# A change to a kernel

A Trainium2 kernel in raw Bass. Each change is traced through the code before it is run; then its result is given, and at the end why.

## The inputs

From the reference program:

~~~python
D_MODEL = 1024
BATCH = 1
SEQ = 512
DEPTH = 2
CHUNK = 64
MEM_LEN = 256
N_MIXERS = 2
N_A = (DEPTH + 1) // 2
N_B = DEPTH // 2
D_LRU = D_MODEL // 2
LRU_BLOCKS = 8
LRU_BLK = D_LRU // LRU_BLOCKS
CONV_WIDTH = 4
LRU_C = 8.0
FOX_HEADS = 8
FOX_HD = 64
FOX_WIDTH = FOX_HEADS * FOX_HD
Q_BLOCK = 128
XA_HEADS = 4
XA_HD = 128
XA_WIDTH = XA_HEADS * XA_HD
D_FF = 4 * D_MODEL
EPS = 1e-6
NEG_INF = -1e30
D_RWKV = D_MODEL // 2
HEAD_SIZE = 64
N_HEADS = D_RWKV // HEAD_SIZE
D_DECAY_LORA = max(32, int(round(1.8 * D_MODEL ** 0.5 / 32)) * 32)
D_AAA_LORA = max(32, int(round(1.8 * D_MODEL ** 0.5 / 32)) * 32)
D_MV_LORA = max(32, int(round(0.7 * D_MODEL ** 0.5 / 32)) * 32)
D_GATE_LORA = max(32, int(round(0.6 * D_MODEL ** 0.8 / 32)) * 32)
D_POOL = D_MODEL // 2
POOL_WINDOWS = (2, 4, 8, 16)
N_POOL_GROUPS = len(POOL_WINDOWS)
POOL_GROUP = D_POOL // N_POOL_GROUPS
D_FF_2 = ((8 * D_MODEL // 3 + 255) // 256) * 256
N_IN = N_SHIFT + D_POOL + 2 * D_MODEL
def setup_inputs(seed=0):
    out = dict(first_inputs(seed))
    for name, value in second_inputs(seed + 1).items():
        if name != "x":
            out[name + "_2"] = value
    return out
def setup_inputs(seed=0):
    import zlib
    import numpy as np
    out = dict(_drawn_inputs(seed))
    spreads = {}
    factors = {'norm_mem': 8.0,
     'xa_q_gain': 8.0,
     'xa_k_gain': 8.0,
     'b_rgate': 8.0,
     'b_igate': 8.0,
     'fox_q_gain': 8.0,
     'fox_k_gain': 8.0,
     'norm1_g_2': 3.423,
     'v_down_2': 5.148,
     'mu_v_2': 8.0,
     'w_up_2': 8.0,
     'a0_2': 8.0,
     'a_up_2': 3.713,
     'v0_2': 41.435,
     'v_up_2': 5.525,
     'k_k_2': 35.336,
     'k_a_2': 5.481,
     'r_k_2': 2.855,
     'lnx_g_2': 7.761,
     'lnx_b_2': 64.0,
     'pool_scale_2': 5.754,
     'norm2_g_2': 7.276}
    for name, (base, spread) in spreads.items():
        noise = np.random.default_rng([zlib.crc32(name.encode()), seed]).standard_normal(out[name].shape)
        drawn = base * np.exp(spread * noise) if base else spread * noise
        out[name] = __import__('jax').numpy.asarray(drawn.astype(out[name].dtype))
    for name, factor in factors.items():
        out[name] = (out[name] * factor).astype(out[name].dtype)
    return out
~~~

## The kernel

This version passes the check below. Parts that the changes do not touch are left out, as marked.

~~~python
from contextlib import ExitStack
import concourse.bass as bass
from concourse import mybir
F32 = mybir.dt.float32
F32R = mybir.dt.float32r
ALU = mybir.AluOpType
ACT = mybir.ActivationFunctionType
AX = mybir.AxisListType
P = 128
D = 1024
T = 512
KT = D // P
# ... lines 13 to 18 left out
HD = 64
XA_H = 4
CH = 64
# ... lines 22 to 33 left out
WIDE = SLAB + FOX_H
# ... lines 35 to 51 left out
    tiles = [
        [("norm_mix", 16), ("norm_mem", 16), ("norm_mlp", 16), ("conv_w", 16), ("conv_b", 4), ("b_rgate", 4),
         ("b_igate", 4), ("lru_lambda", 4), ("xa_q_gain", 2), ("xa_k_gain", 2), ("fox_q_gain", 1),
         ("fox_k_gain", 1), ("c_2", 8), ("final_g_2", 8), ("norm1_g_2", 16)],
        [("norm2_g_2", 16), ("w0_2", 8), ("a0_2", 8), ("v0_2", 4), ("k_k_2", 8), ("k_a_2", 8), ("r_k_2", 8),
         ("lnx_g_2", 8), ("lnx_b_2", 8), ("pool_scale_2", 8), ("mu_shift_2", 30),
# ... lines 58 to 60 left out
    at = {}
    for i, tile in enumerate(tiles):
        row = 0
# ... lines 64 to 68 left out
class Plan:
# ... lines 70 to 74 left out
        self.bank, self.turn = [], []
        self.ring, self.at, self.uses, self.kept = list(range(BANKS)), 0, [0] * BANKS, None
# ... lines 77 to 79 left out
        self.kept, self.ring, self.at = ring[0], ring[1:], 0
    def give_bank(self):
        self.ring, self.at, self.kept = self.ring[self.at:] + self.ring[:self.at] + [self.kept], 0, None
    def add(self, *key, kept=False):
        assert key not in self.job, key
        if kept:
            b = self.kept
        else:
            b = self.ring[self.at]
            self.at = (self.at + 1) % len(self.ring)
        self.bank.append(b)
        self.turn.append(self.uses[b])
        self.uses[b] += 1
        self.job[key] = self.n
        self.n += 1
    def pair(self, *key):
        for i in range(2):
            self.add(*key, i)
# ... lines 98 to 109 left out
        self.add(name, l, s, b, kept=kept)
# ... lines 111 to 115 left out
        self.add(name, l, s, b, x, kept=kept)
# ... lines 117 to 138 left out
    def walk(self):
# ... lines 140 to 195 left out
        for l in range(2):
            for r in range(3) if l == 0 else ():
                self.add("mr", 1, r)
            self.add("ms", 4 + 2 * l)
# ... lines 200 to 219 left out
            self.pair("L", l, 0)
            self.pair("LT", l, 0)
            self.block("v2", l, 0, 1)
            for m in range(NT + 1):
                p = m - 1
# ... lines 225 to 231 stand in the diff
                    self.pair("Arb", l, p)
                    self.half_block("z", l, p // 2, p % 2, 0)
                    self.pair("S", l, p, 0)
                    self.half_block("z", l, p // 2, p % 2, 1)
                    self.pair("U", l, p)
                    self.pair("Y", l, p)
                    break
                for n in range(len(LEVELS)):
                    self.pair("LM", l, m, n)
                    self.pair("TR", l, m, n)
                    if m == 0 and n == 0:
# ... lines 243 to 248 stand in the diff
                        self.pair("WU", l, p)
                    if m and n == 1:
                        self.pair("NH", l, p)
                    if m and n == 2:
                        self.pair("Ark", l, p)
                        self.pair("Arb", l, p)
                    if m and n == 3:
                        self.pair("S", l, p, 1)
                        self.half_block("z", l, p // 2, p % 2, 0, kept=True)
                    if m == 0 and n == 4:
                        for t in range(4):
                            self.add("bon", l, t)
                    if n == 4:
                        for x in range(3):
# ... lines 263 to 269 stand in the diff
                        self.pair("U", l, p)
                    if m and n == 3:
                        self.pair("Y", l, p)
                    if n == 4:
                        self.add("tok", l, m, 3)
                        self.pair("Akk", l, m)
                if m + 1 < NT:
                    self.pair("L", l, m + 1)
                    self.pair("LT", l, m + 1)
                self.pair("AkkV", l, m)
                self.pair("TF", l, m)
# ... lines 281 to 320 left out
    def step(self, ins):
        self.mark(ins)
        self.settle()
    def settle(self):
        self.eng.wait_ge(self.sem, self.n)
def program(nc, d, out):
    plan = Plan()
    J = plan.job
    VEC = vector_rows()
    ctx = ExitStack()
    with ctx:
# ... lines 332 to 335 left out
        psum = ctx.enter_context(nc.psum_tensor("psum", [P, BANKS, 512], F32))
# ... lines 337 to 343 left out
        ident = sb("ident", [P, P])
# ... lines 345 to 348 left out
        sum_64 = sb("sum_64", [P, P])
# ... lines 350 to 358 left out
        incl = sb("incl", [P, P])
# ... lines 360 to 391 left out
        mo = sb("mo", [P, 2 * KT * T])
# ... lines 393 to 400 left out
        def carve(buf, off, *shape):
            n = 1
            for x in shape:
                n *= x
            assert off + n <= buf.shape[1], (off, shape)
            v = buf[:, off:off + n]
            names = "abcd"[:len(shape)]
            if len(shape) == 1:
                return v
            return v.rearrange(f"p ({' '.join(names)}) -> p {' '.join(names)}",
                               **{k: s for k, s in zip(names, shape)})
        B = 4 * T
# ... lines 413 to 454 left out
        x_sq = carve(mo, 0, 4, T)
        mem_part = [slice(4, 8), slice(0, 4)]
        memh, meml = ([x[:, part, :].rearrange("p a (b n) -> p (a b) n", b=2) for part in mem_part] for x in (mh, ml))
        kn, qn, x_sq1 = carve(mo, 0, 4, T), carve(mo, 2 * B, 4, T), carve(mo, 3 * B, 4, T)
        m_sq1, m_rs1 = carve(mo, B, 4, MEM), carve(mo, B + 4 * MEM, 4, MEM)
        R2, K2, A2, KK, BON = (carve(rest, (1 + i) * B, 4, T) for i in range(5))
# ... lines 461 to 463 left out
        HR = carve(rest, o + 2 * T + 4 * HD, T)
# ... lines 465 to 471 left out
        SG, C2, X1, X2 = (carve(mo, i * B, 4, T) for i in range(4))
        Q = 8 * P
        LT, MT, MM0, T1 = (carve(mo, i * T, 2, 4, CH) for i in range(4))
# ... lines 475 to 481 stand in the diff
        KhT = carve(mo, 7 * Q + T, T)
        HS = carve(mo, 7 * Q + T, 2, 4, HD)
        def ring_scratch(l):
            r = raw[:, 1 - plan.slab["g0", (l, 0), 0] % 2, :, :].rearrange("p k n -> p (k n)")
            wu = carve(r, 0, 8, P)
            return wu, wu[:, :, 0:HD], carve(r, Q, 4, P), [VU, carve(r, Q + T, T)]
        mixed = [K2[:, t, :] for t in range(4)] + [A2[:, t, :] for t in range(4)]
        Z = [K2[:, :, t * P:(t + 1) * P] for t in range(4)]
        pool_sum = carve(mo, 7 * Q, 2, T)
        o_val = carve(ho, 0, KT, T)
        o_tok = carve(mo, 0, NT, D)
        made = {}
        def S(name):
            if name not in made:
                made[name] = ctx.enter_context(nc.semaphore(name))
            return made[name]
# ... lines 498 to 518 left out
        def bank(job):
            return psum[:, plan.bank[job], :]
        def ready(eng, job, more=0):
            eng.wait_ge(written, job + 1 + more)
        def evacuated(eng, job, more=0):
            eng.wait_ge(bank_read[plan.bank[job]], plan.turn[job] + 1 + more)
# ... lines 525 to 542 left out
        def bc(m, n=4):
            return m.rearrange("p (a b) -> p a b", a=1).to_broadcast([P, n, m.shape[1]])
# ... lines 545 to 566 left out
        def _(sp):
# ... lines 568 to 570 left out
            for dst, src in vector_loads[0][1::2]:
                sp.dma_start(dst, src).then_inc(s_vec[0], 16)
            def cols(w):
                return w.rearrange("(k p) n -> p k n", p=P)
            def slab(g, src, K=KT, n=SLAB, more=0):
                if g >= 2:
                    sp.wait_ge(raw_used, g - 1 + more)
                dst = raw_wide[:, :, :] if n == WIDE else raw[:, g % 2, 0:K, 0:n]
                sp.dma_start(dst, src).then_inc(landed[g % 2], 16)
# ... lines 580 to 582 left out
            for l in range(2):
                if l == 0:
# ... lines 585 to 589 left out
                    for dst, src in vector_loads[1]:
                        sp.dma_start(dst, src).then_inc(s_vec[1], 16)
# ... lines 592 to 659 left out
        def _(pool):
# ... lines 661 to 687 left out
            q.step(pool.memset(keep[:, 0:T:CH], 0.0))
# ... lines 689 to 704 left out
            q.step(pool.tensor_tensor(ident2[:, :], ident[:, 0:HD], ident[:, HD:P], ALU.add))
            q.step(pool.affine_select(out=strict, in_=blockm[:, 6, :], compare_op=ALU.is_gt, fill=0.0, base=0,
                                      pattern=[[1, P]], channel_multiplier=-1))
# ... lines 708 to 713 stand in the diff
                q.step(pool.affine_select(out=lvl2[:, i, :], in_=lvl2[:, i, :], compare_op=ALU.is_gt, fill=0.0, base=0,
                                          pattern=[[-1, P]], channel_multiplier=1))
            pool.tensor_tensor(lvl[:, :, :], lvl2[:, :, 0:CH], lvl2[:, :, CH:P], ALU.add).then_inc(s_const, 1)
# ... lines 717 to 753 left out
            for l in range(2):
# ... lines 755 to 757 left out
                for t in range(4) if l else ():
                    s = slice(t * P, (t + 1) * P)
                    pool.dma_start(VU[value_rows(t), s], d["v_up_2"][0, :, s]).then_inc(s_lora, 16)
                pool.wait_ge(S("bonus_in"), 4 * l + 4)
                pool.tensor_tensor(K2, K2, C2, ALU.mult).then_inc(S("rows_decayed"), 1)
                pool.tensor_tensor(R2, R2, X1, ALU.mult).then_inc(S("rows_decayed"), 1)
# ... lines 764 to 769 stand in the diff
                    s = slice(t * P, (t + 1) * P)
# ... lines 771 to 774 left out
        def _(act):
# ... lines 776 to 790 left out
            def free(ins, job):
                ins.then_inc(bank_read[plan.bank[job]], 1)
# ... lines 793 to 843 left out
            def attention(name, l, units, base, parts, cols, o, between=None, fill=None):
                for i in range(units + STORE):
# ... lines 846 to 863 left out
                    if u >= 0:
                        j = J[name + "_o", l, u]
                        ready(act, j)
                        dst, src = o(u, bank(j))
                        act.activation(dst, src, ACT.Copy).then_inc(S("att_hi"), 1)
# ... lines 869 to 873 left out
            for dst, src in vector_loads[0][0::2]:
                act.dma_start(dst, src).then_inc(s_vec[0], 16)
# ... lines 876 to 894 left out
            for l in range(2):
# ... lines 896 to 982 left out
                else:
# ... lines 984 to 996 left out
                    def turned(name, dst, gain):
                        for t in range(4):
                            j = J[name, t]
                            ready(act, j)
                            act.activation(dst[:, t, :], bank(j), ACT.Copy, scale=gain).then_inc(S("turned_hi"), 1)
# ... lines 1002 to 1123 left out
            for l in range(2):
# ... lines 1125 to 1176 left out
                for b in range(2):
                    own_part("r2", 1, b, c0 + 2 + b, R2[:, 2 + b, :])
# ... lines 1179 to 1181 left out
                WU, NU, WT, VT = ring_scratch(l)
                def token_major(m, x, dst):
                    j = J["tok", l, m, x]
                    ready(act, j)
                    free(act.activation(dst, bank(j), ACT.Copy), j)
                def four(j):
                    return bank(j)[:, 0:4 * CH].rearrange("p (t n) -> p t n", t=4)
                def turned_left(m):
                    for i in range(2):
                        j = J["LT", l, m, i]
                        ready(act, j)
                        free(act.activation(LT[:, i, :, :], four(j), ACT.Copy), j)
                def level(m, n):
                    for c in range(2):
                        j = J["TR", l, m, n, c]
                        ready(act, j)
                        free(act.activation(MT[:, c, :, :], four(j), ACT.Copy), j)
                def keys_and_values(m):
                    for c in range(2):
                        s = slice(CH * c, CH * c + CH)
                        j = J["AkkV", l, m, c]
# ... lines 1203 to 1215 stand in the diff
                        j = J["WU", l, m, i]
                        ready(act, j)
                        p = bank(j).rearrange("p (j n) -> p j n", j=4)
# ... lines 1219 to 1227 stand in the diff
                        act.wait_ge(S("gs_made"), (2 * NT - 1) * l + 2 * m + c + 1)
# ... lines 1229 to 1235 left out
                def y_out(m):
                    for i in range(2):
# ... lines 1238 to 1240 left out
                        free(act.activation(R2[a:a + HD, :, m * P:(m + 1) * P],
# ... lines 1242 to 1245 left out
                for m in range(NT):
# ... lines 1247 to 1260 left out
                        hi(plan.slab["g0", (l, 0), 0])
# ... lines 1262 to 1267 stand in the diff
                        z_out(m - 1, 0)
# ... lines 1269 to 1272 left out
                    token_major(m, 0, KA[:, 0, :])
# ... lines 1274 to 1277 left out
                    token_major(m, 3, VT[m % 2])
# ... lines 1279 to 1292 left out
                for t in range(4):
                    act.activation(GQ[:, t, :], R2[:, t, :], ACT.Square).then_inc(S("gn_sq"), 1)
# ... lines 1295 to 1303 left out
                for t in range(4):
                    act.wait_ge(S("ya_gated"), 4 * l + t + 1)
                    act.activation(mh[:, t, :], R2[:, t, :], ACT.Copy).then_inc(S("ya_hi"), 1)
# ... lines 1307 to 1403 left out
        def _(dve):
            q = Seq(dve, S("dve_seq"))
            def free(ins, job):
                ins.then_inc(bank_read[plan.bank[job]], 1)
# ... lines 1408 to 1587 left out
            for l in range(2):
# ... lines 1589 to 1695 left out
                else:
# ... lines 1697 to 1710 left out
                    def turned(name, first, high, low, gain):
                        for t in range(4):
                            j = J[name, t]
                            dve.wait_ge(S("turned_hi"), first + t + 1)
                            free(dve.scalar_tensor_tensor(low[:, t, :], bank(j), gain, f32(high[:, t, :]),
                                                          ALU.mult, ALU.subtract), j)
# ... lines 1717 to 1855 left out
            for l in range(2):
# ... lines 1857 to 1883 left out
                for t in range(4):
                    dve.tensor_scalar(KK[:, t, :], K2[:, t, :], V("k_k_2", 4 * l + t), None, ALU.mult).then_inc(S("kk_raw"), 1)
# ... lines 1886 to 1895 left out
                dve.reciprocal(HR, HR).then_inc(S("kk_inv"), 1)
# ... lines 1897 to 1904 left out
                dve.tensor_tensor(A2, X2, KK, ALU.mult).then_inc(S("b_made"), 1)
                dve.wait_ge(S("b_made"), l + 1)
                dve.wait_ge(S("decays"), 3 * l + 3)
                dve.tensor_tensor(A2, A2, C2, ALU.mult).then_inc(S("keys_decayed"), 1)
                dve.tensor_tensor(KK, KK, SG, ALU.mult).then_inc(S("keys_decayed"), 1)
                for b in range(2):
                    before_part("r2", 1, b, V("mu_shift_2", m0 + 2 + b), R2[:, 2 + b, :])
                lo(plan.slab["v2", l, 1])
                v_dst = VD if l else V2
                q.mark(dve.tensor_copy(PC[:, :, :], X1[:, :, CH - 1:T:CH]))
# ... lines 1915 to 1917 left out
                WU, NU, WT, VT = ring_scratch(l)
                def keys_scaled():
                    for t in range(4):
                        q.mark(dve.tensor_scalar(X2[:, t, :], X2[:, t, :], 1.0, V("k_a_2", 4 * l + t), ALU.subtract, ALU.mult))
                    q.settle()
                    q.mark(dve.scalar_tensor_tensor(K2, X2, 1.0, K2, ALU.add, ALU.mult))
                    q.settle()
                def bonus_in(t):
                    dve.scalar_tensor_tensor(X2[:, t, :], R2[:, t, :], V("r_k_2", 4 * l + t), K2[:, t, :], ALU.mult, ALU.mult)\
                       .then_inc(S("bonus_in"), 1)
# ... lines 1928 to 1931 left out
                def bonus():
                    for t in range(4):
                        j = J["bon", l, t]
                        ready(dve, j)
                        free(dve.tensor_tensor(BON[:, t, :], bank(j), V2[:, t, :], ALU.mult), j)
                def p4(j):
# ... lines 1938 to 1955 stand in the diff
                    for i in range(2):
                        j = J["S", l, m, c, i]
                        a = slice(HD * i, HD * i + HD)
# ... lines 1959 to 1965 left out
                def inverse_start(m):
                    for i in range(2):
                        j = J["L", l, m, i]
                        ready(dve, j)
                        free(dve.tensor_tensor(T1[:, i, :, :], pc4(j), bc(lvl[:, 0, :]), ALU.mult), j)
                    for i in range(2):
                        evacuated(dve, J["L", l, m, i])
                        dve.tensor_tensor(MM[m % 2][:, i, :, :], bc(ident2[:, :]), T1[:, i, :, :], ALU.subtract)\
                           .then_inc(S("inv_start"), 1)
                def level_left(m, n):
                    for c in range(2):
                        j = J["LM", l, m, n, c]
                        ready(dve, j)
                        free(dve.tensor_tensor(T1[:, c, :, :], pc4(j), bc(lvl[:, 1 + n, :]), ALU.mult), j)
                def level_right(m, n):
                    for i in range(2):
                        j = J["MLM", l, m, n, i]
                        ready(dve, j)
                        free(dve.tensor_tensor(MM[m % 2][:, i, :, :], MM[m % 2][:, i, :, :], pc4(j), ALU.subtract), j)
# ... lines 1985 to 2072 left out
                dve.reciprocal(HR, HR).then_inc(S("gn_inv"), 1)
                for t in range(7):
# ... lines 2075 to 2079 left out
                    if 1 <= t < 5:
                        evacuated(dve, J["gr", l, t - 1])
                        dve.tensor_tensor(R2[:, t - 1, :], R2[:, t - 1, :], BON[:, t - 1, :], ALU.add).then_inc(S("ya_gated"), 1)
# ... lines 2083 to 2204 left out
        def _(pe):
            todo = [0]
            def start(*key, c=0, jobs=0):
                j = J[key]
                assert j == todo[0], (key, j, todo)
                todo[0] += 1
                if plan.turn[j]:
                    pe.wait_ge(bank_read[plan.bank[j]], plan.turn[j] + (jobs // BANKS) * c)
                return bank(j)
            def done(ins):
                ins.then_inc(written, 1)
# ... lines 2216 to 2223 left out
            def idle_products(n, *key):
                p = ahead(*key)
                for _ in range(n):
                    pe.matmul(p[:, 0:P], ident[:, :], ident[:, :], start=True, stop=True)
# ... lines 2228 to 2376 left out
            for l in range(2):
# ... lines 2378 to 2432 left out
                else:
# ... lines 2434 to 2448 left out
                    def turned(name, src, slab):
                        for s in range(2):
                            for b in range(NT):
                                evacuated(pe, J[slab, l, s, b])
                        for t in range(4):
                            p = start(name, t)
                            for b in range(NT):
                                ins = pe.transpose(p[:, b * P:(b + 1) * P], src[:, b, t * P:(t + 1) * P], ident[:, :])
                            done(ins)
# ... lines 2458 to 2483 left out
                    half = [slice(0, HD), slice(HD, P)]
                    def fox_scores(j):
# ... lines 2486 to 2493 left out
                        for i in range(2):
                            a = slice(HD * i, HD * i + 32 + FOX_H)
# ... lines 2496 to 2499 left out
                    def fox_turn(j, i):
                        p = start("fox_t", l, j, i)
                        pe.wait_ge(S("fox_probs"), 2 * j + i + 1)
                        for k in range(j % NT + 1):
                            ins = pe.transpose(p[:, k * P:(k + 1) * P], f_p[:, (2 * j + i) % 6, k * P:(k + 1) * P], ident[:, :])
                        done(ins)
                    def fox_values(j):
                        h, t = j // NT, j % NT
                        p = start("fox_o", l, j)
                        for i in range(2):
                            evacuated(pe, J["fox_t", l, j, i])
                        for k in range(t + 1):
                            for i in range(2):
                                c = (2 * h + i) * HD
                                ins = pe.matmul(p[half[i], 0:P], vtok[:, k, c:c + HD], f_a[:, (2 * j + i) % 4, k * P:(k + 1) * P],
                                                start=(k == 0), stop=(k == t))
                        done(ins)
                    def fox():
                        for t in range(4):
                            evacuated(pe, J["qT", t])
                        evacuated(pe, J["cum", 0])
# ... lines 2521 to 2526 stand in the diff
                            if j >= 3:
# ... lines 2528 to 2535 left out
                def xa_turn(i, p):
                    for k in range(MT_):
                        for s in range(2):
                            ins = pe.transpose(p[:, k * MEM + s * P:k * MEM + (s + 1) * P],
                                               a_p[:, i % RING, s * MEM + k * P:s * MEM + (k + 1) * P], ident[:, :])
# ... lines 2541 to 2546 left out
                attention("xa", l, 2 * XA_H, 8 * l, xa_scores, xa_turn, xa_values,
                          (lambda: turned("qT", qn, "q")) if l else None, None if l else memory_beside)
# ... lines 2549 to 2573 left out
            for l in range(2):
# ... lines 2575 to 2605 left out
                half = [slice(0, HD), slice(HD, P)]
                def head_sums(p, src):
                    for t in range(4):
                        ins = pe.matmul(p[32 * t:32 * t + 32, :], hsum[:, :], src[:, t, :], start=True, stop=True)
                    return ins
                def head_factors(p, t):
                    a = slice(32 * t, 32 * t + 32)
                    return pe.matmul(p, hexp[a, :], HR[a, :], start=True, stop=True)
                WU, NU, WT, VT = ring_scratch(l)
# ... lines 2615 to 2617 left out
                done(head_sums(start("kn", l), X1))
                linear("r2", l, 1, h, only=0)
                pe.wait_ge(S("kk_inv"), l + 1)
                for t in range(4):
                    done(head_factors(start("kr", l, t), t))
                linear("r2", l, 1, h, only=1)
                linear("v2", l, 0, h, only=0)
# ... lines 2625 to 2639 stand in the diff
                    src = (KK, A2, K2, V2)[x]
                    if (m, x) == (0, 3):
                        pe.wait_ge(S("values"), l + 1)
                    p = start("tok", l, m, x)
                    for t in range(4):
                        part, left = p[:, t * P:(t + 1) * P], src[:, t, m * P:(m + 1) * P]
                        if x == 3:
                            ins = pe.matmul(part, left, cent[:, :], start=True, stop=True)
                        else:
                            ins = pe.transpose(part, left, ident[:, :])
                    done(ins)
                def keys_times_values(m):
# ... lines 2652 to 2655 left out
                    for t in range(4):
                        for i in range(2):
                            for c in range(2):
                                s = chunk[c]
                                ins = pe.matmul(p[c][s, head(i, t)], AK[s, i, t, :], VT[m % 2][s, head(i, t)], start=True, stop=True)
                                if (t, i) == (3, 1):
                                    done(ins)
                def squares_of(name, m, left, right):
                    p = [start(name, l, m, i) for i in range(2)]
                    for t in range(4):
                        for c in range(2):
                            for i in range(2):
                                a, s = half[i], slice(m * P + CH * c, m * P + CH * c + CH)
                                ins = pe.matmul(p[i][chunk[c], t * CH:(t + 1) * CH], left[a, t, s], right[a, t, s],
# ... lines 2670 to 2677 stand in the diff
                                ins = pe.matmul(p[c][half[i], t * CH:(t + 1) * CH], MM[m % 2][chunk[c], i, t, :], ident2[chunk[c], :],
                                                start=True, stop=True)
                                if (t, i) == (3, 1):
                                    done(ins)
                def level_left(m, n):
# ... lines 2683 to 2689 left out
                    for t in range(4):
                        for i in range(2):
                            for c in range(2):
                                ins = pe.matmul(p[c][half[i], t * CH:(t + 1) * CH], LT[chunk[c], i, t, :], MM[m % 2][chunk[c], i, t, :],
# ... lines 2694 to 2700 stand in the diff
                        evacuated(pe, J["TR", l, m, n, c])
                    p = [start("MLM", l, m, n, i) for i in range(2)]
                    for t in range(4):
                        for c in range(2):
                            for i in range(2):
                                ins = pe.matmul(p[i][chunk[c], t * CH:(t + 1) * CH], MT[half[i], c, t, :], T1[half[i], c, t, :],
                                                start=True, stop=True)
                                if (t, c) == (3, 1):
                                    done(ins)
# ... lines 2710 to 2720 stand in the diff
                        evacuated(pe, J["AkkV", l, m, i])
                    evacuated(pe, J["tok", l, m, 0])
                    for i in range(2):
                        p = start("WU", l, m, i)
                        for t in range(4):
# ... lines 2726 to 2737 stand in the diff
                    evacuated(pe, J["tok", l, m, 1])
                    evacuated(pe, J["tok", l, m, 2])
                    cs = state_chunks(m)
                    p = [start("NH", l, m, c) for c in cs]
                    for t in range(4):
                        g = slice(t * HD, (t + 1) * HD)
                        w = slice(4 * HD + t * HD, 4 * HD + (t + 1) * HD)
                        for i in range(2):
                            for c in cs:
                                s = chunk[c]
                                pe.matmul(p[c][half[i], g], WU[s, 4 * i + t, 0:HD], BT[s, head(i, t)], start=True, stop=True)
                        for i in range(2):
                            for c in cs:
                                s = chunk[c]
                                pe.matmul(p[c][half[i], w], KhT[s, head(i, t)], VT[m % 2][s, head(i, t)], start=True, stop=False)
                        for i in range(2):
                            for c in cs:
                                s = chunk[c]
                                ins = pe.matmul(p[c][half[i], w], BT[s, head(i, t)], WU[s, 4 * i + t, HD:P],
# ... lines 2757 to 2759 left out
                def state_step(m, c):
# ... lines 2761 to 2765 left out
                    for t in range(4):
                        for i in range(2):
                            a = half[i]
                            ins = pe.matmul(p[i][a, t * HD:(t + 1) * HD], GS[a, c, t, :], ST[a, cc % 3, t, :], start=True, stop=True)
# ... lines 2770 to 2776 stand in the diff
                        for c in range(2):
                            for i in range(2):
                                a, s = half[i], chunk[c]
                                ins = pe.matmul(p[i][s, t * HD:(t + 1) * HD], WT[a, t, s], ST[a, (2 * m + c) % 3, t, :],
# ... lines 2781 to 2783 left out
                def outputs(m):
                    for i in range(2):
                        evacuated(pe, J["Ark", l, m, i])
                    p = [start("Y", l, m, i) for i in range(2)]
                    for t in range(4):
                        o = slice(t * P, (t + 1) * P)
                        for i in range(2):
                            pe.matmul(p[i][half[i], o], VT[m % 2][:, head(i, t)], AR[:, 4 * i + t, :], start=(t == 0), stop=False)
                    for t in range(4):
                        for c in range(2):
                            for i in range(2):
                                a, x = half[i], t * P + CH * c
                                pe.matmul(p[i][a, x:x + CH], ST[a, (2 * m + c) % 3, t, :],
                                          R2[a, t, m * P + CH * c:m * P + CH * c + CH], start=False, stop=False)
                    for i in range(2):
                        evacuated(pe, J["U", l, m, i])
                        evacuated(pe, J["Arb", l, m, i])
                    for t in range(4):
                        o = slice(t * P, (t + 1) * P)
                        for i in range(2):
                            ins = pe.matmul(p[i][half[i], o], NU[:, 4 * i + t, :], AB[:, 4 * i + t, :], start=False, stop=(t == 3))
                            if t == 3:
                                done(ins)
                def values_part(a, b):
                    linear_part(("v2", l, 1, 1), 1, h, slice(0, T), range(a, b))
                def z_part(t, x, a, b):
                    linear_part(("z", l, t // 2, t % 2, x), t % 2, h, slice(x * 2 * P, (x + 1) * 2 * P), range(a, b))
                squares_of("L", 0, KK, A2)
                squares_of("LT", 0, A2, KK)
                linear("v2", l, 0, h, only=1)
                for m in range(NT):
# ... lines 2815 to 2835 left out
                    level_left(m, 2)
# ... lines 2837 to 2844 stand in the diff
                    if m:
                        values_new(m - 1)
                        z_part(m - 1, 0, 3, 6)
# ... lines 2848 to 2853 stand in the diff
                    level_right(m, 3)
                    if m:
# ... lines 2856 to 2865 stand in the diff
                    level_right(m, 4)
                    tokens(m, 3)
                    squares_of("Akk", m, K2, KK)
                    if m + 1 < NT:
                        squares_of("L", m + 1, KK, A2)
                        squares_of("LT", m + 1, A2, KK)
# ... lines 2872 to 2874 left out
                        z_part(m - 1, 1, 0, 4 if m < NT - 1 else KT)
# ... lines 2876 to 2884 stand in the diff
                values_new(m)
# ... lines 2886 to 2896 left out
                done(head_sums(start("gvar", l), GQ))
                linear("g0", (l, 0), 0, h, only=1)
                pe.wait_ge(S("gn_inv"), l + 1)
                for t in range(4):
                    done(head_factors(start("gr", l, t), t))
# ... lines 2902 to 2989 left out
~~~

## The check

Each version is built for the chip and then run in the instruction-level simulator with its race detector on. The run must end, and the outputs must be finite and agree with the reference within bounds. A version can fail by a data race, a semaphore race, a deadlock, NaN or inf, wrong values, a read of memory that it has not written, or a refusal by the build. The simulator fills memory that was never written with NaN and refuses most reads of bytes that still belong to an earlier tile.

## Change 1, to the kernel above

~~~diff
--- before.py
+++ after.py
@@ -225,7 +225,7 @@
                 if m == NT:
                     self.give_bank()
                     self.pair("WU", l, p)
-                    self.add("WT", l, p)
+                    self.pair("WT", l, p)
                     self.pair("Ark", l, p)
                     for c in state_chunks(p):
                         self.add("NH", l, p, c)
@@ -243,6 +243,7 @@
                         self.block("v2", l, 1, 0)
                     if m == 0 and n == 3:
                         self.block("v2", l, 1, 1, kept=True)
+                        self.add("bs", l)
                     if m >= 2 and n == 0:
                         self.half_block("z", l, (m - 2) // 2, (m - 2) % 2, 1, kept=True)
                     if m and n == 0:
@@ -263,7 +264,7 @@
                             self.add("tok", l, m, x)
                     self.pair("MLM", l, m, n)
                     if m and n == 0:
-                        self.add("WT", l, p)
+                        self.pair("WT", l, p)
                     if m and n == 1:
                         self.pair("S", l, p, 0)
                     if m and n == 2:
@@ -475,7 +476,7 @@
         MB = carve(mo, 2 * Q, 8, P)
         MM = [MM0, carve(mo, 6 * T, 2, 4, CH)]
         AK = GS = carve(mo, 7 * T, 2, 4, CH)
-        AR, AB = carve(mo, 4 * Q, 8, P), carve(mo, 5 * Q, 8, P)
+        AR, AB, both_rows = carve(mo, 4 * Q, 8, P), carve(mo, 5 * Q, 8, P), carve(mo, 4 * Q, 2 * Q)
         GQ = carve(mo, 4 * Q, 4, T)
         KA = carve(mo, 6 * Q, 2, T)
         BT = carve(mo, 7 * Q, T)
@@ -708,6 +709,7 @@
             q.step(pool.affine_select(out=incl[:, :], in_=blockm[:, 6, :], compare_op=ALU.is_ge, fill=0.0, base=0,
                                       pattern=[[1, P]], channel_multiplier=-1))
             q.step(pool.tensor_tensor(strict2[:, :], strict[:, 0:CH], strict[:, CH:P], ALU.add))
+            q.step(pool.tensor_tensor(incl[:, 0:CH], incl[:, 0:CH], incl[:, CH:P], ALU.add))
             for i in range(6):
                 q.step(pool.tensor_tensor(lvl2[:, i, :], blockm[:, i + 1, :], blockm[:, i, :], ALU.subtract))
             for i in range(6):
@@ -764,6 +766,7 @@
                 pool.wait_ge(S("keys_decayed"), 2 * l + 2)
                 pool.wait_ge(S("rows_decayed"), 2 * l + 2)
                 pool.memset(MB, 0.0).then_inc(S("mb_zero"), 1)
+                pool.memset(both_rows, 0.0).then_inc(S("rows_zero"), 1)
                 pool.wait_ge(S("values"), l + 1)
                 pool.dma_start(GU[:, 0, :], d["g_up_2"][l, 0:P, :]).then_inc(s_lora, 16)
                 for t in range(4):
@@ -1203,13 +1206,12 @@
                         ready(act, j)
                         free(act.activation(KA[s, 1, :], bank(j)[s, :], ACT.Copy), j)
                 def inverse(m):
-                    for i in range(2):
-                        j = J["TF", l, m, i]
+                    for c in range(2):
+                        j = J["TF", l, m, c]
                         ready(act, j)
-                        p = bank(j).rearrange("p (h n) -> p h n", h=4)
-                        for c in range(2):
-                            s = slice(CH * c, CH * c + CH)
-                            ins = act.activation(MB[s, 4 * i:4 * i + 4, s], p[0:CH, :, s], ACT.Copy)
+                        s = slice(CH * c, CH * c + CH)
+                        for i in range(2):
+                            ins = act.activation(MB[s, 4 * i:4 * i + 4, s], four(j)[HD * i:HD * i + HD], ACT.Copy)
                         free(ins, j)
                 def keys_values_solved(m):
                     for i in range(2):
@@ -1219,9 +1221,10 @@
                         act.activation(WU[:, 4 * i:4 * i + 4, 0:HD], p[:, :, 0:HD], ACT.Copy)
                         free(act.activation(WU[:, 4 * i:4 * i + 4, HD:P], p[:, :, HD:P], ACT.Copy, scale=-1.0), j)
                 def keys_turned(m):
-                    j = J["WT", l, m]
-                    ready(act, j)
-                    free(act.activation(WT, bank(j).rearrange("p (j n) -> p j n", j=4), ACT.Copy), j)
+                    for c in range(2):
+                        j = J["WT", l, m, c]
+                        ready(act, j)
+                        free(act.activation(WT[:, :, CH * c:CH * c + CH], four(j), ACT.Copy), j)
                 def state_inputs(m):
                     for c in state_chunks(m):
                         j = J["NH", l, m, c]
@@ -1262,6 +1265,9 @@
                     level(m, 2)
                     level(m, 3)
                     if m == 0:
+                        j = J["bs", l]
+                        ready(act, j)
+                        free(act.activation(HR, bank(j), ACT.Copy), j)
                         own_part("v2", 1, 1, c0 + 11, v_dst[:, 3, :])
                         hi(plan.slab["z", l, 1])
                     if m:
@@ -1938,18 +1944,22 @@
                     return bank(j).rearrange("p (j n) -> p j n", j=4)
                 def pc4(j):
                     return bank(j)[:, 0:4 * CH].rearrange("p (j n) -> p j n", j=4)
-                def masked(name, m, i, dst, mask):
-                    j = J[name, l, m, i]
-                    ready(dve, j)
-                    free(dve.tensor_tensor(dst[:, 4 * i:4 * i + 4, :], p4(j), bc(mask[:, :]), ALU.mult), j)
                 def keys_masked(m):
                     for i in range(2):
                         j = J["Akk", l, m, i]
                         ready(dve, j)
                         free(dve.tensor_tensor(AK[:, i, :, :], pc4(j), bc(strict2[:, :]), ALU.mult), j)
                 def rows_masked(m, name, dst):
+                    if m == 0 and name == "Ark":
+                        dve.wait_ge(S("rows_zero"), l + 1)
                     for i in range(2):
-                        masked(name, m, i, dst, incl)
+                        j = J[name, l, m, i]
+                        ready(dve, j)
+                        for c in range(2):
+                            s = slice(CH * c, CH * c + CH)
+                            ins = dve.tensor_tensor(dst[s, 4 * i:4 * i + 4, s], pc4(j)[s],
+                                                    bc(incl[:, 0:CH])[s], ALU.mult)
+                        free(ins, j)
                 def state_step(m, c):
                     cc = 2 * m + c
                     evacuated(dve, J["NH", l, m, c])
@@ -2521,6 +2531,8 @@
                         for j in range(PAIRS + 3):
                             if j < PAIRS:
                                 fox_scores(j)
+                            if j in (8, 12):
+                                idle_products(7, "fox_t", l, j - 2, 0)
                             if 2 <= j < PAIRS + 2:
                                 fox_turn(j - 2, 0)
                                 fox_turn(j - 2, 1)
@@ -2625,15 +2637,6 @@
                 pe.wait_ge(S("keys_decayed"), 2 * l + 2)
                 half = [slice(0, HD), slice(HD, P)]
                 chunk = [slice(0, CH), slice(CH, P)]
-                def products(name, m, left, right):
-                    ms = slice(m * P, (m + 1) * P)
-                    p = [start(name, l, m, i) for i in range(2)]
-                    for t in range(4):
-                        for i in range(2):
-                            a = half[i]
-                            ins = pe.matmul(p[i][:, t * P:(t + 1) * P], left[a, t, ms], right[a, t, ms], start=True, stop=True)
-                            if t == 3:
-                                done(ins)
                 def head(i, t):
                     return slice((2 * t + i) * HD, (2 * t + i + 1) * HD)
                 def tokens(m, x):
@@ -2670,8 +2673,8 @@
                                                 start=True, stop=True)
                                 if (t, c) == (3, 1):
                                     done(ins)
-                def turned(m, n):
-                    p = [start("TR", l, m, n, c) for c in range(2)]
+                def turned(m, *name):
+                    p = [start(*name, c) for c in range(2)]
                     for t in range(4):
                         for i in range(2):
                             for c in range(2):
@@ -2694,7 +2697,7 @@
                                                 start=True, stop=True)
                                 if (t, i) == (3, 1):
                                     done(ins)
-                    turned(m, n)
+                    turned(m, "TR", l, m, n)
                 def level_right(m, n):
                     for c in range(2):
                         evacuated(pe, J["LM", l, m, n, c])
@@ -2710,11 +2713,7 @@
                 def inverse_turned(m):
                     for i in range(2):
                         evacuated(pe, J["MLM", l, m, len(LEVELS) - 1, i])
-                    for i in range(2):
-                        p = start("TF", l, m, i)
-                        for t in range(4):
-                            ins = pe.transpose(p[0:CH, t * P:(t + 1) * P], MM[m % 2][:, i, t, :], ident[:, :])
-                        done(ins)
+                    turned(m, "TF", l, m)
                 def solve(m):
                     for i in range(2):
                         evacuated(pe, J["TF", l, m, i])
@@ -2726,12 +2725,15 @@
                             ins = pe.matmul(p[:, t * P:(t + 1) * P], MB[:, 4 * i + t, :], KA[:, :, head(i, t)], start=True, stop=True)
                         done(ins)
                 def solve_turned(m):
-                    p = start("WT", l, m)
+                    p = [start("WT", l, m, c) for c in range(2)]
                     for t in range(4):
                         for i in range(2):
-                            ins = pe.matmul(p[half[i], t * P:(t + 1) * P], KA[:, 0, head(i, t)], MB[:, 4 * i + t, :],
-                                            start=True, stop=True)
-                    done(ins)
+                            for c in range(2):
+                                s = chunk[c]
+                                ins = pe.matmul(p[c][half[i], t * CH:(t + 1) * CH], KA[s, 0, head(i, t)], MB[s, 4 * i + t, s],
+                                                start=True, stop=True)
+                                if (t, i) == (3, 1):
+                                    done(ins)
                 def state_inputs(m):
                     for i in range(2):
                         evacuated(pe, J["WU", l, m, i])
@@ -2770,7 +2772,8 @@
                             if t == 3:
                                 done(ins)
                 def values_new(m):
-                    evacuated(pe, J["WT", l, m])
+                    for c in range(2):
+                        evacuated(pe, J["WT", l, m, c])
                     pe.wait_ge(S("state"), (4 * NT - 2) * l + 4 * m + 2)
                     p = [start("U", l, m, i) for i in range(2)]
                     for t in range(4):
@@ -2837,8 +2840,8 @@
                     if m == 0:
                         values_part(4, 5)
                     if m:
-                        products("Ark", m - 1, K2, R2)
-                        products("Arb", m - 1, A2, R2)
+                        squares_of("Ark", m - 1, K2, R2)
+                        squares_of("Arb", m - 1, A2, R2)
                     level_right(m, 2)
                     if m == 0:
                         values_part(5, 7)
@@ -2848,6 +2851,8 @@
                     level_left(m, 3)
                     if m == 0:
                         values_part(7, KT)
+                        pe.wait_ge(S("bonus_in"), 4 * l + 4)
+                        done(head_sums(start("bs", l), X2))
                     if m:
                         state_step(m - 1, 1)
                         z_part(m - 1, 0, 6, KT)
@@ -2856,10 +2861,9 @@
                         outputs(m - 1)
                     level_left(m, 4)
                     if m == 0:
+                        evacuated(pe, J["bs", l])
                         for t in range(4):
-                            pe.wait_ge(S("bonus_in"), 4 * l + t + 1)
-                            p = start("bon", l, t)
-                            done(pe.matmul(p, sum_64[:, :], X2[:, t, :], start=True, stop=True))
+                            done(head_factors(start("bon", l, t), t))
                         pe.wait_ge(S("rows_decayed"), 2 * l + 2)
                     for x in range(3):
                         tokens(m, x)
@@ -2876,9 +2880,9 @@
                 m = NT - 1
                 solve(m)
                 solve_turned(m)
-                products("Ark", m, K2, R2)
+                squares_of("Ark", m, K2, R2)
                 state_inputs(m)
-                products("Arb", m, A2, R2)
+                squares_of("Arb", m, A2, R2)
                 linear_half("z", l, m // 2, h, m % 2, 0, 2 * P)
                 state_step(m, 0)
                 linear_half("z", l, m // 2, h, m % 2, 1, 2 * P)
~~~

### Trace

1. The hunks, in order.
 - Plan: `WT` becomes a pair at both places, and one job `("bs", l)` follows `block("v2", l, 1, 1, kept=True)` at m=0, n=3.
 - Buffers: `both_rows` is a view of mo[4Q:6Q], over AR and AB.
 - Pool: `incl` is folded into its first 64 columns, and a memset of `both_rows` raises `rows_zero`.
 - ScalarE: `inverse` reads TF per chunk, `keys_turned` reads two WT banks, and a copy of `bs` goes into HR.
 - VectorE: `masked` goes, and `rows_masked` writes only diagonal blocks.
 - TensorE: `idle_products` is added in fox, `products` goes, and `squares_of` makes Ark/Arb. `turned` takes a name, and TF and WT go by chunk. `values_new` waits for two WT banks, and `bon` comes from `head_sums` then `head_factors`.

2. Layout of mo, in elements. Q=1024, T=512, B=2048. SG is 0..2048, C2 2048..4096, X1 4096..6144, X2 6144..8192. AR is 4096..5120 and AB 5120..6144, so `both_rows` is exactly X1. KA, BT and KhT lie over X2.

3. Does the memset hit X1 while something still reads it? The printed late readers are Pool's `R2*X1` and VectorE's `q.mark(dve.tensor_copy(PC..., X1[...]))`. Pool waits `rows_decayed` ≥ 2l+2 before the memset, so its own multiply is complete. The PC copy comes after both `keys_decayed` increments, so `keys_decayed` alone does not cover it. But Pool also waited `bonus_in` ≥ 4l+4. `bonus_in(t)` writes X2, which `keys_scaled` consumes, and reads the K2 it makes, so `keys_scaled` precedes it. That function's `q.settle()` waits for every mark so far, the PC copy included. The copy is complete before the fourth `bonus_in`. TensorE's read of X1 for `kn` lies before `kk_inv`, far earlier. Closed.

4. Are the off-diagonal blocks zero when `outputs` reads AR with K=128? `rows_masked` waits `rows_zero` ≥ l+1 on the first Ark: l=0 needs 1, l=1 needs 2, one increment per layer. The one memset covers AB as well, and Arb follows Ark on VectorE. Later trips write only `dst[s, 4i:4i+4, s]`, so the zeros last. GQ overwrites the region only after the loop, and layer 1 zeroes it again.

5. Mask and shapes. `incl` is triangular inside 64-blocks of `blockm[:, 6, :]`: rows 0..63 are nonzero in columns 0..63, rows 64..127 in 64..127. The sum of the halves leaves each row its own block's triangle. The in-place Pool add has identical output and first-input patterns, and `q.step` waits after it. The `[64, 4, 64]` output, `pc4(j)[s]` and `bc(incl[:, 0:CH])[s]` agree. One input is PSUM and one SBUF, both starting at 64c. The PSUM skill page permits one PSUM tensor input for VectorE. Only the second chunk frees the bank; VectorE is strict FIFO by the TensorE page, and the semaphore sits on the last engine instruction.

6. Ark from `squares_of`: for t, c, i it writes `p[i][chunk[c], t*CH..]` from `left[a,t,s]` and `right[a,t,s]`, with done at (3,1) once per i. That is the diagonal block of the old product; the rest was masked to zero. Job keys ("Ark", l, m, i) are unchanged. The tail order Ark, NH, Arb matches the plan.

7. TF: `turned` gives `p[c][half[i], t] = MM[chunk c, i, t]` transposed through `ident2`. `inverse` copies partitions 64i..64i+63 of bank c into `MB[s, 4i:4i+4, s]`, shape [64, 4, 64] on both sides. The old code also moved partitions 0..63 to 64..127 on ScalarE. Keys ("TF", l, m, c) match `pair`. Each bank is freed after both i, and `solve` waits for both banks.

8. WT: MB is block diagonal, so `KA[s,0,head]^T @ MB[s,4i+t,s]` is the whole former chunk-c half. Two different banks hold the chunks. Row tile c goes always to bank c, so different row tiles do not share a bank. ScalarE writes `WT[:, :, 64c:64c+64]`, and `values_new` waits for both evacuations.

9. Does the extra WT job bring a bank cycle? With seven ring banks during the loop, the jobs after m≥1, n=0 run WU0 WU1 MLM0 MLM1 WT0 WT1 LM LM TR TR NH NH. LM[1] needs WU0 freed, TR[0] WU1, TR[1] MLM0, NH[0] MLM1 and NH[1] WT0. MLM frees are needed by LM's own input. NH is reached only after TR has been made, and no printed evacuation of WT waits for a later job than itself.

10. `bs` in the plan: it follows the kept v2 job and precedes MLM at n=3. TensorE issues `values_part(7, KT)`, then `bs`, then `level_right(m, 3)`. Its bank's previous job lies seven ring jobs back, before MLM2, LM3 and TR3, hence at TR2; ScalarE freed that for level 2. ScalarE takes `bs` after `level(m, 3)`, whose TR3 precedes `bs`, and before `own_part` of v2, which is already produced. That order has no cycle.

11. Can `pe.wait_ge(S("bonus_in"), 4*l+4)` at n=3 hang? Formerly the wait stood at n=4 after `level_left(m, 4)`. If VectorE issued the last `bonus_in` after `level_right(0, 3)`, that would need MLM3, which TensorE issues after `bs`. The VectorE calls of `bonus_in` are left out, so this cannot be closed from print; nothing printed puts them that late.

12. HR: the old contents were read by `kr` on TensorE, earlier than `bs`, and `ready(act, j)` covers that. VectorE's reciprocal was fenced by `kk_inv`. `evacuated(pe, J["bs", l])` waits for the ScalarE copy before `head_factors` reads HR. The later group-norm writes depend on `gvar`, after `bon`. `head_sums` fills all 128 rows of the bank (4×32), so the copy reads no unwritten bytes. X2 is read by `bs` before `tok` is issued, hence before KA overwrites it.

13. Is `hexp` times `hsum` equal to `sum_64`? The definitions are left out. The pair already carries a per-head sum out and a per-head factor back for `kn`/`kr`, so the structure fits; the scale rests on unseen constants.

14. `idle_products(7, "fox_t", l, j-2, 0)` for j=8, 12 writes `p[:, 0:P]` of the bank that `fox_turn(j-2, 0)` takes next. That bank's columns from 0 are then overwritten by transposes on the same engine, in order. `ident` is long ready.

15. Weighing: every printed access closes. The riskiest new access is the Pool memset over X1, closed by `bonus_in` behind `q.settle()`. What remains is the place of `bonus_in` on VectorE (hang) and the scale of `hsum`/`hexp` (values). The forecast is that the version passes.

Verdict before the run: it passes the check (chance of passing: 80 in 100).

### Result

The version passed the check. It also gave the right result on a Trainium2 chip.

## Why change 1 passed

A near version failed with a data race:

~~~text
PsumBankConflict: PSUM bank conflict (core 0): PE WRITE(psum) and the earlier PE WRITE(psum) both use PSUM bank 3, partitions 0-31, and nothing orders them: the earlier instruction is PE instruction #6317 and engine PE is only synchronized with PE instructions through #6292. PSUM collision: two Tensor Engine matmuls from different row tiles (stationary operands at SBUF partitions 0 and 64, tiling mode 64x64) write the same PSUM bank quadrant (partitions 0-63 and 0-63) without ordering. The PE array runs different row tiles of one tiling mode concurrently; on trn2 this is NRT error 1004 (PSUM_COLLISION) at 4 or more fp32 columns per matmul and silently wrong sums at 1-2 columns.
[cut]
~~~

From that version to this one (the hunks that bear on the fault; one other is left out):

~~~diff
--- before.py
+++ after.py
@@ -226,5 +226,5 @@
                     self.give_bank()
                     self.pair("WU", l, p)
-                    self.add("WT", l, p)
+                    self.pair("WT", l, p)
                     self.pair("Ark", l, p)
                     for c in state_chunks(p):
@@ -265,5 +265,5 @@
                     self.pair("MLM", l, m, n)
                     if m and n == 0:
-                        self.add("WT", l, p)
+                        self.pair("WT", l, p)
                     if m and n == 1:
                         self.pair("S", l, p, 0)
@@ -477,5 +477,5 @@
         MM = [MM0, carve(mo, 6 * T, 2, 4, CH)]
         AK = GS = carve(mo, 7 * T, 2, 4, CH)
-        AR, AB = carve(mo, 4 * Q, 8, CH), carve(mo, 5 * Q, 8, CH)
+        AR, AB, both_rows = carve(mo, 4 * Q, 8, P), carve(mo, 5 * Q, 8, P), carve(mo, 4 * Q, 2 * Q)
         GQ = carve(mo, 4 * Q, 4, T)
         KA = carve(mo, 6 * Q, 2, T)
@@ -767,4 +767,5 @@
                 pool.wait_ge(S("rows_decayed"), 2 * l + 2)
                 pool.memset(MB, 0.0).then_inc(S("mb_zero"), 1)
+                pool.memset(both_rows, 0.0).then_inc(S("rows_zero"), 1)
                 pool.wait_ge(S("values"), l + 1)
                 pool.dma_start(GU[:, 0, :], d["g_up_2"][l, 0:P, :]).then_inc(s_lora, 16)
@@ -1221,7 +1222,8 @@
                         free(act.activation(WU[:, 4 * i:4 * i + 4, HD:P], p[:, :, HD:P], ACT.Copy, scale=-1.0), j)
                 def keys_turned(m):
-                    j = J["WT", l, m]
-                    ready(act, j)
-                    free(act.activation(WT, bank(j).rearrange("p (j n) -> p j n", j=4), ACT.Copy), j)
+                    for c in range(2):
+                        j = J["WT", l, m, c]
+                        ready(act, j)
+                        free(act.activation(WT[:, :, CH * c:CH * c + CH], four(j), ACT.Copy), j)
                 def state_inputs(m):
                     for c in state_chunks(m):
@@ -1953,6 +1951,14 @@
                         free(dve.tensor_tensor(AK[:, i, :, :], pc4(j), bc(strict2[:, :]), ALU.mult), j)
                 def rows_masked(m, name, dst):
+                    if m == 0 and name == "Ark":
+                        dve.wait_ge(S("rows_zero"), l + 1)
                     for i in range(2):
-                        masked(name, m, i, dst, incl[:, 0:CH])
+                        j = J[name, l, m, i]
+                        ready(dve, j)
+                        for c in range(2):
+                            s = slice(CH * c, CH * c + CH)
+                            ins = dve.tensor_tensor(dst[s, 4 * i:4 * i + 4, s], pc4(j)[s],
+                                                    bc(incl[:, 0:CH])[s], ALU.mult)
+                        free(ins, j)
                 def state_step(m, c):
                     cc = 2 * m + c
@@ -2720,11 +2726,13 @@
                         done(ins)
                 def solve_turned(m):
-                    p = start("WT", l, m)
+                    p = [start("WT", l, m, c) for c in range(2)]
                     for t in range(4):
-                        for c in range(2):
-                            for i in range(2):
-                                s, x = chunk[c], t * P + CH * c
-                                ins = pe.matmul(p[half[i], x:x + CH], KA[s, 0, head(i, t)], MB[s, 4 * i + t, s], start=True, stop=True)
-                    done(ins)
+                        for i in range(2):
+                            for c in range(2):
+                                s = chunk[c]
+                                ins = pe.matmul(p[c][half[i], t * CH:(t + 1) * CH], KA[s, 0, head(i, t)], MB[s, 4 * i + t, s],
+                                                start=True, stop=True)
+                                if (t, i) == (3, 1):
+                                    done(ins)
                 def state_inputs(m):
                     for i in range(2):
@@ -2765,5 +2773,6 @@
                                 done(ins)
                 def values_new(m):
-                    evacuated(pe, J["WT", l, m])
+                    for c in range(2):
+                        evacuated(pe, J["WT", l, m, c])
                     pe.wait_ge(S("state"), (4 * NT - 2) * l + 4 * m + 2)
                     p = [start("U", l, m, i) for i in range(2)]
@@ -2781,9 +2790,7 @@
                     p = [start("Y", l, m, i) for i in range(2)]
                     for t in range(4):
-                        for c in range(2):
-                            for i in range(2):
-                                s, x = chunk[c], t * P + CH * c
-                                pe.matmul(p[i][half[i], x:x + CH], VT[m % 2][s, head(i, t)], AR[s, 4 * i + t, :],
-                                          start=((t, c) == (0, 0)), stop=False)
+                        o = slice(t * P, (t + 1) * P)
+                        for i in range(2):
+                            pe.matmul(p[i][half[i], o], VT[m % 2][:, head(i, t)], AR[:, 4 * i + t, :], start=(t == 0), stop=False)
                     for t in range(4):
                         for c in range(2):
@@ -2796,11 +2803,9 @@
                         evacuated(pe, J["Arb", l, m, i])
                     for t in range(4):
-                        for c in range(2):
-                            for i in range(2):
-                                s, x = chunk[c], t * P + CH * c
-                                ins = pe.matmul(p[i][half[i], x:x + CH], NU[s, 4 * i + t, :], AB[s, 4 * i + t, :],
-                                                start=False, stop=((t, c) == (3, 1)))
-                                if (t, c) == (3, 1):
-                                    done(ins)
+                        o = slice(t * P, (t + 1) * P)
+                        for i in range(2):
+                            ins = pe.matmul(p[i][half[i], o], NU[:, 4 * i + t, :], AB[:, 4 * i + t, :], start=False, stop=(t == 3))
+                            if t == 3:
+                                done(ins)
                 def values_part(a, b):
                     linear_part(("v2", l, 1, 1), 1, h, slice(0, T), range(a, b))
~~~

The easiest place to break was `solve_turned`. It now multiplies 64-row slices, `KA[s, 0, head(i, t)]` with `s = chunk[c]`, so its stationary operands start at partitions 0 and 64, two row tiles. `p = [start("WT", l, m, c) for c in range(2)]` gives each chunk its own bank, and `p[c][half[i], ...]` keeps row tile c in bank c. The kernel before the change used all 128 rows and one bank.

The near version sent both chunks to one bank: `p[half[i], x:x + CH]` with `KA[s, 0, ...]`. The message reports exactly that kind of pair: operands at partitions 0 and 64, mode 64x64, both writing partitions 0-63 of bank 3. Its `outputs` had the same hazard, with `VT[m % 2][s, ...]` and `NU[s, ...]` into `p[i]`. The message does not name the pair; `solve_turned` is likely, being issued first. The passing `outputs` contracts all 128 rows, which needs the off-diagonal zeros of AR and AB: `pool.memset(both_rows, 0.0)` and the wait on `rows_zero`.

The deciding rule is in the message and in the Trainium skill's PSUM page: different row tiles must not write one bank at the same time, and software must keep them apart.

The trace in hindsight. The forecast was right. Step 8 decided it: "Row tile c goes always to bank c, so different row tiles do not share a bank." Step 4 covered the zeros that let `outputs` contract 128 rows. Step 11 left open the place of `bonus_in` on VectorE, and step 13 the scale of `hsum` and `hexp`; the pass settles both, as no hang and values within bounds. Steps 3, 4, 5 and 14 also leaned on left-out lines: the call of `keys_scaled`, the order of the `rows_masked` calls, the contents of `blockm` and the definition of `ahead`.

To carry over. When a 128-row matmul is split into 64-row products, check for each PSUM bank that all unordered writes of one tiling mode into the same quadrant come from one row tile, and that any product left at 128 rows reads zeros outside its diagonal blocks.
